# A change to a kernel

A Trainium2 kernel in Tile. Each change is traced through the code before it is run; then its result is given, and at the end why.

## The inputs

From the reference program:

~~~python
D_MODEL = 1024
BATCH = 1
SEQ = 512
DEPTH = 2
CTX_LEN = 256
GRID_W = 64
EPS = 1e-6
N_MOD = 9
D_FF = 2816
FNET_GROUPS = 4
FNET_GROUP_DIM = 128
FNET_DIM = FNET_GROUPS * FNET_GROUP_DIM
NA_HEADS = 8
NA_HEAD_DIM = 64
NA_DIM = NA_HEADS * NA_HEAD_DIM
NA_KH = 8
NA_KW = 16
AB_IN_DIM = FNET_DIM + 3 * NA_DIM
AB_OUT_DIM = FNET_DIM + NA_DIM
MLA_HEADS = 8
MLA_NOPE = 128
MLA_ROPE = 64
MLA_V = 128
MLA_Q_RANK = 384
MLA_KV_RANK = 128
MLA_IN_DIM = MLA_Q_RANK + MLA_KV_RANK + MLA_ROPE
ROPE_BASE = 10000.0
Q_BLOCK = 128
N_EVEN = (DEPTH + 1) // 2
N_ODD = DEPTH // 2
kernel_name = "hybrid_fnet_natten_mla_macaron_dit"
_drawn_inputs = setup_inputs
def setup_inputs(seed: int = 0) -> dict:
    key = jax.random.key(seed)
    ks = jax.random.split(key, 24)
    f32 = jnp.float32
    def nrm(k, shape, std):
        return jax.random.normal(k, shape, f32) * std
    return {
        "x": nrm(ks[0], (BATCH, SEQ, D_MODEL), 1.0),
        "c": nrm(ks[1], (BATCH, D_MODEL), 1.0),
        "ctx": nrm(ks[2], (BATCH, CTX_LEN, D_MODEL), 1.0),
        "c_ctx": nrm(ks[3], (D_MODEL,), 1.0),
        "ada_w": nrm(ks[4], (DEPTH, D_MODEL, N_MOD * D_MODEL), 0.5 * D_MODEL ** -0.5),
        "ada_b": nrm(ks[5], (DEPTH, N_MOD * D_MODEL), 0.02),
        "norm_g": 1.0 + nrm(ks[6], (DEPTH, 3, D_MODEL), 0.02),
        "ffn_w_gate": nrm(ks[7], (DEPTH, 2, D_MODEL, D_FF), D_MODEL ** -0.5),
        "ffn_w_up": nrm(ks[8], (DEPTH, 2, D_MODEL, D_FF), D_MODEL ** -0.5),
        "ffn_w_down": nrm(ks[9], (DEPTH, 2, D_FF, D_MODEL), D_FF ** -0.5),
        "ab_w_in": nrm(ks[10], (N_EVEN, D_MODEL, AB_IN_DIM), D_MODEL ** -0.5),
        "ab_rpb": nrm(ks[11], (N_EVEN, NA_HEADS, 2 * NA_KH - 1, 2 * NA_KW - 1), 0.1),
        "ab_w_out": nrm(ks[12], (N_EVEN, AB_OUT_DIM, D_MODEL), AB_OUT_DIM ** -0.5),
        "mla_w_in": nrm(ks[13], (N_ODD, D_MODEL, MLA_IN_DIM), D_MODEL ** -0.5),
        "mla_g_q": 1.0 + nrm(ks[14], (N_ODD, MLA_Q_RANK), 0.02),
        "mla_g_kv": 1.0 + nrm(ks[15], (N_ODD, MLA_KV_RANK), 0.02),
        "mla_w_uq": nrm(ks[16], (N_ODD, MLA_Q_RANK, MLA_HEADS * (MLA_NOPE + MLA_ROPE)), MLA_Q_RANK ** -0.5),
        "mla_w_uk": nrm(ks[17], (N_ODD, MLA_KV_RANK, MLA_HEADS * MLA_NOPE), MLA_KV_RANK ** -0.5),
        "mla_w_uv": nrm(ks[18], (N_ODD, MLA_KV_RANK, MLA_HEADS * MLA_V), MLA_KV_RANK ** -0.5),
        "mla_w_o": nrm(ks[19], (N_ODD, MLA_HEADS * MLA_V, D_MODEL), (MLA_HEADS * MLA_V) ** -0.5),
        "final_g": 1.0 + nrm(ks[20], (D_MODEL,), 0.02),
    }
def setup_inputs(seed=0):
    import zlib
    import numpy as np
    out = dict(_drawn_inputs(seed))
    spreads = {}
    factors = {'ctx': 2.76,
     'norm_g': 8.0,
     'ab_rpb': 8.0,
     'mla_g_q': 8.0,
     'mla_g_kv': 8.0,
     'final_g': 2.956}
    for name, (base, spread) in spreads.items():
        noise = np.random.default_rng([zlib.crc32(name.encode()), seed]).standard_normal(out[name].shape)
        drawn = base * np.exp(spread * noise) if base else spread * noise
        out[name] = __import__('jax').numpy.asarray(drawn.astype(out[name].dtype))
    for name, factor in factors.items():
        out[name] = (out[name] * factor).astype(out[name].dtype)
    return out
~~~

## The kernel

This version passes the check below. Parts that the changes do not touch are left out, as marked.

~~~python
from contextlib import ExitStack
import numpy as np
import concourse.bass as bass
import concourse.tile as tile
from concourse import mybir
from concourse.masks import make_identity
F32 = mybir.dt.float32
F32R = mybir.dt.float32r
AF = mybir.ActivationFunctionType
ALU = mybir.AluOpType
AX = mybir.AxisListType
P = 128
D = 1024
KD = D // P
SEQ = 512
CTX = 256
T = SEQ + CTX
FF = 2816
NF = FF // P
EPS = 1e-6
NEG = -1e30
LAT = (0, SEQ, 0)
CTXG = (SEQ, CTX, 1)
BOTH = (LAT, CTXG)
HALVES = ((0, 256, 0), (256, 256, 0))
NH = 260
NC = 130
def _program(tc, A, stages=None):
    nc = tc.nc
    es = ExitStack()
    PS = bass.MemoryType.PSUM
    def pool(name, bufs, stack=es, **kw):
        return stack.enter_context(tc.tile_pool(name=name, bufs=bufs, **kw))
# ... lines 34 to 38 left out
    ident = const.tile([P, P], F32, name="ident")
    make_identity(nc, ident)
    ones = const.tile([P, P], F32, name="ones")
    nc.vector.memset(ones, 1.0)
    eps = const.tile([P, 1], F32, name="eps")
    nc.vector.memset(eps, EPS)
    def cload(name, shape):
        t = const.tile(shape, F32, name="c_" + name)
        nc.scalar.dma_start(t, A[name])
        return t
    cond = cload("cond", [P, KD, 2])
    adab = cload("ada_b", [P, 2, 9 * KD, 2])
# ... lines 51 to 54 left out
    sc = const.tile([P, KD, 2], F32, name="sc")
    nc.scalar.activation(sc, cond, AF.Silu)
    sel = const.tile([P, KD, 4, 32], F32R, name="sel")
    nc.vector.memset(sel.bitcast(F32), 0.0)
    for q in range(4):
        nc.scalar.copy(sel[:, :, q, 0:2], sc)
        nc.vector.tensor_tensor(sel[:, :, q, 2:4], sc, sel[:, :, q, 0:2].bitcast(F32), op=ALU.subtract)
    onesel = const.tile([P, 2, 4, 32], F32R, name="onesel")
    nc.vector.memset(onesel.bitcast(F32), 0.0)
    for v in range(2):
        nc.scalar.copy(onesel[:, v, :, v:v + 1], ones[:, 0:4].rearrange("p (a b) -> p a b", b=1))
    xk = []
    for k in range(KD):
        xk.append(const.tile([P, T], F32, name=f"x{k}"))
        nc.scalar.dma_start(xk[k][:, 0:SEQ], A["xT"][k][:, 0:SEQ])
    for k in range(KD):
        nc.scalar.dma_start(xk[k][:, SEQ:T], A["xT"][k][:, SEQ:T])
    mod = [[const.tile([P, KD, 2], F32, name=f"mod{l}_{m}") for m in range(9)] for l in range(2)]
    amul = [[const.tile([P, KD, 2], F32, name=f"am{l}_{j}") for j in range(3)] for l in range(2)]
    def split(hi, lo, src):
        nc.scalar.copy(hi, src)
        nc.vector.tensor_tensor(lo, src, hi.bitcast(F32), op=ALU.subtract)
    def wload(src, cols=1024, pool=None):
        pool = pool or wp
        w = w32p.tile([P, 1024], F32, name="w32")
        nc.sync.dma_start(w[:, :cols], src)
        hi = pool.tile([P, 1024], F32R, name="whi", bufs=None if pool is wp else 2)
        lo = pool.tile([P, 1024], F32R, name="wlo", bufs=None if pool is wp else 2)
        split(hi[:, :cols], lo[:, :cols], w[:, :cols])
        return hi, lo
    def mod_done(l, m):
        j, kind = divmod(m, 3)
        if kind == 1:
            nc.vector.scalar_tensor_tensor(amul[l][j], mod[l][m], 1.0, ng[:, 3 * l + j],
                                           op0=ALU.add, op1=ALU.mult)
        if kind == 2 and j != 1:
            nc.vector.tensor_scalar(mod[l][m], mod[l][m], 0.5, None, op0=ALU.mult)
    def mod_spread(l, m, ps, ncol, tpool):
        t = tpool.tile([P, 1024], F32, name="gt")
        nc.vector.transpose(t, ps)
        tv = t.rearrange("p (n q j) -> p n q j", q=4, j=32)
        for q in range(4):
            r = slice(32 * q, 32 * q + 32)
            o = mod[l][m][r]
            nc.vector.tensor_tensor(o, tv[r, :, q, 0:2], adab[r, l, m * KD:(m + 1) * KD, :], op=ALU.add)
            if ncol == 4:
                nc.vector.tensor_tensor(o, o, tv[r, :, q, 2:4], op=ALU.add)
        mod_done(l, m)
    def gemv_first(ps_pool, tpool):
        for m in (1, 0):
            ps = ps_pool.tile([P, 1024], F32, name="bg")
            for k in range(KD):
                wh, wl = wload(A["ada_w"][0, k * P:(k + 1) * P, m * D:(m + 1) * D])
                st_ = sel[:, k].rearrange("p a b -> p (a b)")
                for half in range(2):
                    c = slice(half * 512, (half + 1) * 512)
                    nc.tensor.matmul(ps[:, c], st_, wh[:, c], start=(k == 0), stop=False)
                    nc.tensor.matmul(ps[:, c], st_, wl[:, c], start=False, stop=(k == KD - 1))
            mod_spread(0, m, ps, 4, tpool)
    def after(inst, dep):
        tc.add_manual_dep(inst.ins, dep.ins.name,
                          mybir.DependencyInfo(mybir.DependencyClass.NoSync, mybir.DependencyReason.DATA),
                          reason="order")
    def gemv(l, m, acc_pool, ps_pool, dep=None):
        acc = [acc_pool.tile([P, 1024], F32, name=f"gacc{v}") for v in range(2)]
        for k in range(KD):
            w = w32p.tile([P, 1024], F32, name="w32")
            nc.sync.dma_start(w, A["ada_w"][l, k * P:(k + 1) * P, m * D:(m + 1) * D])
            for v in range(2):
                if k == 0:
                    i = nc.vector.tensor_scalar(acc[v], w, sc[:, k, v:v + 1], None, op0=ALU.mult)
                    if dep is not None:
                        after(i, dep)
                else:
                    nc.vector.scalar_tensor_tensor(acc[v], w, sc[:, k, v:v + 1], acc[v],
                                                   op0=ALU.mult, op1=ALU.add)
        ps = ps_pool.tile([P, 1024], F32, name="bg")
        for v in range(2):
            hi = wp.tile([P, 1024], F32R, name="whi")
            lo = wp.tile([P, 1024], F32R, name="wlo")
            split(hi, lo, acc[v])
            st_ = onesel[:, v].rearrange("p a b -> p (a b)")
            for half in range(2):
                c = slice(half * 512, (half + 1) * 512)
                nc.tensor.matmul(ps[:, c], st_, hi[:, c], start=(v == 0), stop=False)
                nc.tensor.matmul(ps[:, c], st_, lo[:, c], start=False, stop=(v == 1))
        mod_spread(l, m, ps, 2, acc_pool)
    def rms_rows(srcs, n, dim, np_, sm, adder=None):
        adder = adder or nc.vector
        acc = np_.tile([P, 512], F32, name="acc")
        for i, s in enumerate(srcs):
            if i == 0:
                nc.scalar.activation(acc[:, :n], s, AF.Square)
            else:
                sq = np_.tile([P, 512], F32, name="sq")
                nc.scalar.activation(sq[:, :n], s, AF.Square)
                adder.tensor_tensor(acc[:, :n], acc[:, :n], sq[:, :n], op=ALU.add)
        nt = n // P
        pst = sm.tile([P, 512], F32, name="sm")
        for i in range(nt):
            nc.tensor.matmul(pst[:, i:i + 1], acc[:, i * P:(i + 1) * P], ones[:, 0:1], start=True, stop=True)
        st = tiny.tile([P, 12], F32, name="st")
        v, r, y = st[:, 0:nt], st[:, 4:4 + nt], st[:, 8:8 + nt]
        nc.vector.tensor_scalar(v, pst[:, 0:nt], 1.0 / dim, EPS, op0=ALU.mult, op1=ALU.add)
        nc.scalar.activation(r, pst[:, 0:nt], AF.Sqrt, scale=1.0 / dim, bias=eps)
        nc.vector.reciprocal(r, r)
        nc.vector.tensor_tensor(y, r, r, op=ALU.mult)
        nc.vector.tensor_tensor(y, y, v, op=ALU.mult)
        nc.vector.tensor_scalar(y, y, -0.5, 1.5, op0=ALU.mult, op1=ALU.add)
        nc.vector.tensor_tensor(r, r, y, op=ALU.mult)
        dg = np_.tile([P, 512], F32, name="dg", bufs=1)
        for i in range(nt):
            nc.vector.tensor_scalar(dg[:, i * P:(i + 1) * P], ident, st[:, 4 + i:5 + i], None, op0=ALU.mult)
        pb = sm.tile([P, 512], F32, name="sm")
        nc.tensor.matmul(pb[:, :n], ones, dg[:, :n], start=True, stop=True)
        return pb
    def norm(l, j, groups, hh, hl, np_, sm, adder=None):
        a = amul[l][j]
        sh = mod[l][3 * j]
        for (t0, n, v) in groups:
            pb = rms_rows([xk[k][:, t0:t0 + n] for k in range(KD)], n, D, np_, sm, adder)
            for k in range(KD):
                s = slice(t0, t0 + n)
                tmp = np_.tile([P, 512], F32, name="tmp")
                nc.vector.scalar_tensor_tensor(tmp[:, :n], xk[k][:, s], a[:, k, v:v + 1], pb[:, :n],
                                               op0=ALU.mult, op1=ALU.mult)
                nc.scalar.activation(hh[k][:, s], tmp[:, :n], AF.Identity, bias=sh[:, k, v:v + 1])
                last = nc.vector.scalar_tensor_tensor(hl[k][:, s], tmp[:, :n], sh[:, k, v:v + 1],
                                                      hh[k][:, s].bitcast(F32), op0=ALU.add, op1=ALU.subtract)
        return last
    def mm3(out, whi, wlo, xhi, xlo, first=True, last=True):
        nc.tensor.matmul(out, whi, xhi, start=first, stop=False)
        nc.tensor.matmul(out, whi, xlo, start=False, stop=False)
        nc.tensor.matmul(out, wlo, xhi, start=False, stop=last)
    def proj(ps, whi, wlo, hh, hl, groups, group_major=False):
        if group_major:
            order = [(k, g) for g in groups for k in range(KD)]
        else:
            order = [(k, g) for k in range(KD) for g in groups]
        for k, (t0, n, v) in order:
            c = slice(k * P, (k + 1) * P)
            s = slice(t0, t0 + n)
            mm3(ps[:, s], whi[:, c], wlo[:, c], hh[k][:, s], hl[k][:, s], k == 0, k == KD - 1)
    def down(acts, wts, gate, groups, sm):
        na = len(acts)
        for d in range(KD):
            c = slice(d * P, (d + 1) * P)
            pd = [sm.tile([P, 512], F32, name="sm") for _ in groups]
            for p, (t0, n, v) in zip(pd, groups):
                s = slice(t0, t0 + n)
                for i in range(na):
                    mm3(p[:, :n], wts[i][0][:, c], wts[i][1][:, c], acts[i][0][:, s], acts[i][1][:, s],
                        i == 0, i == na - 1)
                nc.vector.scalar_tensor_tensor(xk[d][:, s], p[:, :n], gate[:, d, v:v + 1], xk[d][:, s],
                                               op0=ALU.mult, op1=ALU.add)
    def hpool(stack):
        hp = pool("hp", 1, stack)
        hh = [hp.tile([P, T], F32R, name=f"hh{k}") for k in range(KD)]
        hl = [hp.tile([P, T], F32R, name=f"hl{k}") for k in range(KD)]
        return hh, hl
    def ffn(l, s, groups, parts, hooks=(), first=False):
        with ExitStack() as st:
            big = pool("big", 2, st, space=PS)
            sm = pool("sm", 4, st, space=PS)
            wx = pool("wx", 1, st)
            tp = pool("tp", 2, st)
            ap = pool("ap", 4, st)
            gp = pool("gp", 1, st)
            np_ = pool("np", 2, st)
            hh, hl = hpool(st)
            if first:
                gemv_first(big, gp)
            dep = norm(l, 2 * s, parts, hh, hl, np_, sm, nc.gpsimd)
            wi = 2 * l + s
            gate = mod[l][6 * s + 2]
            acts = {}
            hooks = dict(hooks)
            def act(i, pg, pu, grps):
                if i not in acts:
                    acts[i] = (ap.tile([P, T], F32R, name="ah"), ap.tile([P, T], F32R, name="al"))
                ah, al = acts[i]
                t0 = grps[0][0]
                n = sum(g[1] for g in grps)
                sl = slice(t0, t0 + n)
                sg = tp.tile([P, T], F32, name="sg")
                nc.scalar.activation(sg[:, :n], pg[:, sl], AF.Silu)
                a32 = tp.tile([P, T], F32, name="a32", bufs=1)
                nc.vector.tensor_tensor(a32[:, :n], sg[:, :n], pu[:, sl], op=ALU.mult)
                split(ah[:, sl], al[:, sl], a32[:, :n])
            def gu(i, g, u, grps):
                pg = big.tile([P, 1024], F32, name="bg")
                pu = big.tile([P, 1024], F32, name="bg")
                if i == 0:
                    for (t0, n, v) in parts:
                        for k in range(KD):
                            c = slice(k * P, (k + 1) * P)
                            sl = slice(t0, t0 + n)
                            for ps, w in ((pg, g), (pu, u)):
                                mm3(ps[:, sl], w[0][:, c], w[1][:, c], hh[k][:, sl], hl[k][:, sl],
                                    k == 0, k == KD - 1)
                else:
                    proj(pg, g[0], g[1], hh, hl, grps)
                    proj(pu, u[0], u[1], hh, hl, grps)
                act(i, pg, pu, grps)
            def dw(i):
                return wload(A["ffn_d"][wi, i])
            e1, e2 = NF - 2, NF - 1
            for i in range(NF - 1):
                for (l_, m_) in hooks.get(i, ()):
                    gemv(l_, m_, gp, big, dep)
                g = wload(A["ffn_gu"][wi, 0, i])
                u = wload(A["ffn_gu"][wi, 1, i])
                gu(i, g, u, groups if i < e1 else parts[:1])
                if i % 2 == 0 and i >= 2:
                    pr = (i - 2, i - 1)
                    down([acts.pop(f) for f in pr], [dw(f) for f in pr], gate, groups, sm)
            w1 = (g, u)
            w2 = (wload(A["ffn_gu"][wi, 0, e2], pool=wx), wload(A["ffn_gu"][wi, 1, e2], pool=wx))
            gu(e2, *w2, parts[:1])
            dws = [dw(e1), dw(e2)]
            down([acts[e1], acts[e2]], dws, gate, parts[:1], sm)
            gu(e1, *w1, parts[1:])
            gu(e2, *w2, parts[1:])
            down([acts[e1], acts[e2]], dws, gate, parts[1:], sm)
    def fnet_na():
        gate = mod[0][5]
        dq = [[dram.tile([P, T], F32, name=f"dq{c}_{i}") for i in range(2)] for c in range(4)]
        dk = [[dram.tile([P, T], F32, name=f"dk{c}_{i}") for i in range(2)] for c in range(4)]
# ... lines 283 to 286 left out
        with ExitStack() as s1:
            big = pool("big", 2, s1, space=PS)
            sm = pool("sm", 4, s1, space=PS)
            hh, hl = hpool(s1)
            with ExitStack() as s2:
                np_ = pool("np", 2, s2)
                norm(0, 1, BOTH, hh, hl, np_, sm, nc.gpsimd)
            with ExitStack() as s2:
                tb = pool("tb", 1, s2)
                ft = pool("ft", 1, s2)
                qp = pool("qp", 2, s2)
                cdh = tb.tile([P, 256], F32R, name="cdh")
                cdl = tb.tile([P, 256], F32R, name="cdl")
                cnh = tb.tile([P, 4, 2, NH], F32R, name="cnh")
                cnl = tb.tile([P, 4, 2, NH], F32R, name="cnl")
                cch = tb.tile([P, 2, 2, NC], F32R, name="cch")
                ccl = tb.tile([P, 2, 2, NC], F32R, name="ccl")
                def tload(hi, lo, src, cols):
                    w = w32p.tile([P, 1024], F32, name="w32")
                    nc.sync.dma_start(w[:, :cols], src)
                    split(hi, lo, w[:, :cols])
                def tables():
                    tload(cdh, cdl, A["t_cd"], 256)
                    for tt in range(4):
                        tload(cnh[:, tt].rearrange("p a b -> p (a b)"),
                              cnl[:, tt].rearrange("p a b -> p (a b)"), A["t_cn"][tt], 2 * NH)
                    tload(cch.rearrange("p t a b -> p (t a b)"), ccl.rearrange("p t a b -> p (t a b)"),
                          A["t_cc"], 4 * NC)
                def project(c, group_major=False):
                    w = wload(A["ab_in"][c])
                    p = big.tile([P, 1024], F32, name="bg")
                    proj(p, w[0], w[1], hh, hl, BOTH, group_major)
                    return p
                def qk(c, which):
                    pq = project(4 + 4 * which + c)
                    qh = qp.tile([P, T], F32R, name="qh")
                    ql = qp.tile([P, T], F32R, name="ql")
                    if which == 0:
                        nc.scalar.activation(qh, pq[:, :T], AF.Copy, scale=0.125)
                        nc.vector.scalar_tensor_tensor(ql, pq[:, :T], 0.125, qh.bitcast(F32),
                                                       op0=ALU.mult, op1=ALU.subtract)
                        for i, t in enumerate((qh, ql)):
                            tb_ = t.bitcast(F32)
                            nc.gpsimd.dma_start(dq[c][i][:, 0:384], tb_[:, 64:448])
                            nc.gpsimd.dma_start(dq[c][i][:, 384:448], tb_[:, 0:64])
                            nc.gpsimd.dma_start(dq[c][i][:, 448:768], tb_[:, 448:768])
                    else:
                        split(qh, ql, pq[:, :T])
                        for i, t in enumerate((qh, ql)):
                            nc.gpsimd.dma_start(dk[c][i], t.bitcast(F32))
                def fnet(pu):
                    uh = ft.tile([P, T], F32R, name="uh")
                    ul = ft.tile([P, T], F32R, name="ul")
                    split(uh, ul, pu[:, :T])
                    a32 = ft.tile([P, T], F32, name="a32")
                    for (base, nt, ch, cl, m, half) in ((0, 4, cnh, cnl, NH, 260), (SEQ, 2, cch, ccl, NC, 129)):
                        abh = ft.tile([P, 1024], F32R, name="abh")
                        abl = ft.tile([P, 1024], F32R, name="abl")
                        for t2 in range(nt // 2):
                            pab = sm.tile([P, 512], F32, name="sm")
# ... lines 347 to 352 left out
                        pq = [sm.tile([P, 512], F32, name="sm") for _ in range(2)]
# ... lines 354 to 358 left out
                        qs = ft.tile([P, NH], F32, name="qs")
                        nc.scalar.copy(qs[:, :m], pq[1][:, 0:m])
                        n = nt * P
                        nc.vector.tensor_tensor(a32[:, base:base + half], pq[0][:, 0:half], qs[:, 0:half],
                                                op=ALU.subtract)
                        rv = slice(259, 7, -1) if base == 0 else slice(127, 0, -1)
                        nc.vector.tensor_tensor(a32[:, base + half:base + n], pq[0][:, rv], qs[:, rv], op=ALU.add)
                    ah = ap.tile([P, T], F32R, name="ah")
                    al = ap.tile([P, T], F32R, name="al")
# ... lines 368 to 377 left out
            V = vp.tile([P, 6, 8, P], F32R, name="V")
            for half in range(2):
                wv = [wload(A["ab_v"][half, kk]) for kk in range(2)]
                for tp2 in range(3):
                    pv = sm.tile([P, 512], F32, name="sm")
                    for e in range(2):
                        tt = 2 * tp2 + e
                        ts_ = slice(tt * P, (tt + 1) * P)
                        for k in range(KD):
                            wh, wl = wv[k // 4]
                            cs = slice((k % 4) * 256, (k % 4 + 1) * 256)
                            mm3(pv[:, e * 256:(e + 1) * 256], hh[k][:, ts_], hl[k][:, ts_],
                                wh[:, cs], wl[:, cs], k == 0, k == KD - 1)
                    for e in range(2):
# ... lines 392 to 395 left out
        with ExitStack() as s3:
# ... lines 397 to 405 left out
            def stacks(c, e):
                hs = slice(64 * e, 64 * e + 64)
                q = kp.tile([P, T], F32R, name="qs")
                qb = q.bitcast(F32)
                nc.sync.dma_start(qb[hs], dq[c][0][hs])
                nc.sync.dma_start(qb[hi_h if e == 0 else lo_h], dq[c][1][hs])
                kt = kp.tile([P, T], F32R, name="kd")
                kb = kt.bitcast(F32)
                nc.sync.dma_start(kb[lo_h], dk[c][0][hs])
                nc.sync.dma_start(kb[hi_h], dk[c][0][hs])
                return q, kt
            def head(h, qs, qr, kd, kl, dst, o32):
                bt = np2.tile([P, 2, 256], F32, name="bt", bufs=2)
                nc.sync.dma_start(bt, A["na_bias"][h])
                pTh = pp.tile([P, 4, 512], F32R, name="pTh")
                pTl = pp.tile([P, 4, 512], F32R, name="pTl")
                kdc = kd[:, 0:SEQ].rearrange("p (c b) -> p c b", b=P)
                klc = kl[:, 0:SEQ].rearrange("p (c b) -> p c b", b=P)
                for b in range(4):
                    cs = slice(b, b + 2) if b < 3 else slice(0, 4, 3)
                    bs = slice(b * P, (b + 1) * P)
                    ps = ss.tile([P, 512], F32, name="ss")
# ... lines 428 to 431 left out
                    s = np2.tile([P, 256], F32, name="s")
# ... lines 433 to 439 left out
                    t = tiny.tile([P, 8], F32, name="t8")
# ... lines 441 to 443 left out
                    p = np2.tile([P, 512], F32, name="p")
# ... lines 445 to 449 left out
                    dg = np2.tile([P, P], F32, name="dg")
                    nc.vector.tensor_scalar(dg, ident, t[:, 6:7], None, op0=ALU.mult)
                    pt = tps.tile([P, 512], F32, name="tps")
# ... lines 453 to 456 left out
                ps = ss.tile([P, 512], F32, name="ss")
# ... lines 458 to 462 left out
                t = tiny.tile([P, 8], F32, name="t8")
                nc.vector.tensor_reduce(t[:, 0:2], ps.rearrange("p (b k) -> p b k", b=2), op=ALU.max, axis=AX.X,
                                        negate=True)
                p = np2.tile([P, 512], F32, name="p")
# ... lines 467 to 471 left out
                pt = tps.tile([P, 512], F32, name="tps")
                for b in range(2):
                    dg = np2.tile([P, P], F32, name="dg")
# ... lines 475 to 478 left out
                ch = pp.tile([P, 512], F32R, name="ch", bufs=1)
                cl = pp.tile([P, 512], F32R, name="cl", bufs=1)
                split(ch, cl, pt)
                po = pos.tile([P, 512], F32, name="po")
# ... lines 483 to 492 left out
                ot = op.tile([P, 512], F32, name="ot")
# ... lines 494 to 496 left out
                po = pos.tile([P, 512], F32, name="po")
# ... lines 498 to 501 left out
                ot = op.tile([P, 512], F32, name="ot")
                nc.scalar.copy(ot[dst, 0:256], po[64:128, 0:256])
                nc.vector.tensor_tensor(o32[dst, SEQ:T], po[0:64, 0:256], ot[dst, 0:256], op=ALU.add)
            def na_pair(c):
                kl = kp.tile([P, T], F32R, name="kl", bufs=2)
                o32 = op.tile([P, T], F32, name="o32")
                for e in range(2):
                    q, kt = stacks(c, e)
                    if e == 0:
                        nc.sync.dma_start(kl.bitcast(F32), dk[c][1])
                    hs = slice(64 * e, 64 * e + 64)
                    head(2 * c + e, q, hs, kt, kl, hs, o32)
                return o32
            def oact(o32):
                ah = ap.tile([P, T], F32R, name="ah")
                al = ap.tile([P, T], F32R, name="al")
                split(ah, al, o32)
                return ah, al
            def dwt(f0):
                return [wload(A["ab_out"][f0 + i]) for i in range(2)]
# ... lines 522 to 536 left out
    def mla():
# ... lines 538 to 540 left out
        with ExitStack() as st:
            cp = pool("cp", 1, st)
            kvh = cp.tile([P, T], F32R, name="kvh")
            kvl = cp.tile([P, T], F32R, name="kvl")
            krh = cp.tile([P, T], F32R, name="krh")
            krl = cp.tile([P, T], F32R, name="krl")
            cth = cp.tile([P, 6, P], F32R, name="cth")
            ctl = cp.tile([P, 6, P], F32R, name="ctl")
            sq_ = ExitStack()
            rp_ = pool("rcp", 1, sq_, side="right")
            cqh = [rp_.tile([P, SEQ], F32R, name=f"cqh{i}") for i in range(3)]
            cql = [rp_.tile([P, SEQ], F32R, name=f"cql{i}") for i in range(3)]
            cos = rp_.tile([P, SEQ], F32, name="cos")
            sin = rp_.tile([P, SEQ], F32, name="sin")
            nc.scalar.dma_start(cos, A["t_cos"])
            nc.scalar.dma_start(sin, A["t_sin"])
            def rope(dst, src, tp):
                shf = tp.tile([P, SEQ], F32, name="shf", bufs=1)
                nc.vector.stream_shuffle(shf, src, [*range(16, 32), *range(16)])
                nc.vector.tensor_tensor(shf, shf, sin, op=ALU.mult)
                nc.vector.tensor_tensor(dst, src, cos, op=ALU.mult)
                nc.vector.tensor_tensor(dst, dst, shf, op=ALU.add)
# ... lines 563 to 565 left out
            with ExitStack() as s1:
# ... lines 567 to 570 left out
                def zproj(c, grps, **kw):
                    w = wload(A["mla_in"][c])
                    p = big.tile([P, 1024], F32, name="bg")
                    proj(p, w[0], w[1], hh, hl, grps, **kw)
                    return p
                p = [zproj(i, (LAT,)) for i in range(2)]
                zq = [zp.tile([P, SEQ], F32, name=f"zq{i}") for i in range(3)]
# ... lines 578 to 581 left out
                kv32 = zp.tile([P, T], F32, name="kv32")
                nc.scalar.copy(kv32, pkv[:, :T])
                pr = zproj(4, BOTH)
                zr = zp.tile([P, T], F32, name="zr")
                nc.scalar.copy(zr, pr[:, :T])
                pb = rms_rows(zq, SEQ, 384, np_, sm, nc.gpsimd)
                for i in range(3):
                    tmp = np_.tile([P, 512], F32, name="tmp")
                    nc.vector.scalar_tensor_tensor(tmp, zq[i], gq[:, i:i + 1], pb, op0=ALU.mult, op1=ALU.mult)
                    split(cqh[i], cql[i], tmp)
                for (t0, n, v) in BOTH:
                    s = slice(t0, t0 + n)
                    pb = rms_rows([kv32[:, s]], n, 128, np_, sm)
                    nc.vector.scalar_tensor_tensor(kv32[:, s], kv32[:, s], gkv[:, 0:1], pb[:, :n],
                                                   op0=ALU.mult, op1=ALU.mult)
                split(kvh, kvl, kv32)
                kr32 = zp.tile([P, SEQ], F32, name="kr32")
# ... lines 599 to 601 left out
                ptk = big.tile([P, 1024], F32, name="bg")
# ... lines 603 to 610 left out
            with ExitStack() as s2:
                qp = pool("qp", 1, s2)
                def queries(c):
# ... lines 614 to 616 left out
                    pq = big.tile([P, 1024], F32, name="bg")
# ... lines 618 to 622 left out
                    qnh = qp.tile([P, 1024], F32R, name="qnh")
                    qnl = qp.tile([P, 1024], F32R, name="qnl")
# ... lines 625 to 627 left out
                    pr_ = sm.tile([P, 512], F32, name="sm")
# ... lines 629 to 631 left out
                    zr_ = qp.tile([P, SEQ], F32, name="zr_")
                    nc.scalar.copy(zr_, pr_)
                    r32 = qp.tile([P, SEQ], F32, name="r32")
                    rope(r32, zr_, qp)
                    qre = qa.tile([P, SEQ], F32R, name=f"qre{c}")
                    qro = qa.tile([P, SEQ], F32R, name=f"qro{c}")
                    nc.scalar.copy(qre[lo_h], r32[lo_h])
                    nc.scalar.copy(qro[hi_h], r32[hi_h])
                    nc.vector.tensor_tensor(qre[hi_h], r32[lo_h], qre[lo_h].bitcast(F32), op=ALU.subtract)
                    nc.vector.tensor_tensor(qro[lo_h], r32[hi_h], qro[hi_h].bitcast(F32), op=ALU.subtract)
                    qph = qa.tile([P, 1024], F32R, name=f"qph{c}")
                    qpl = qa.tile([P, 1024], F32R, name=f"qpl{c}")
                    for e in range(2):
                        cs = slice(e * P, (e + 1) * P)
                        es_ = slice(e * 512, (e + 1) * 512)
                        pqp = sm.tile([P, 512], F32, name="sm")
# ... lines 648 to 658 left out
            def attend(c):
                w = w32p.tile([P, 1024], F32, name="w32")
                nc.sync.dma_start(w[:, :256], A["mla_ukv"][c][:, 256:512])
                uvh = up.tile([P, 256], F32R, name="uvh")
                uvl = up.tile([P, 256], F32R, name="uvl")
# ... lines 664 to 666 left out
                for e in range(2):
                    qr = hi_h if e else lo_h
                    qs = qro if e else qre
                    ah = ap.tile([P, SEQ], F32R, name="ah")
                    al = ap.tile([P, SEQ], F32R, name="al")
                    for hb in range(2):
                        pTh = pp.tile([P, 6, 256], F32R, name="pTh")
                        pTl = pp.tile([P, 6, 256], F32R, name="pTl")
                        for b2 in range(2):
# ... lines 676 to 679 left out
                            ps = ss.tile([P, 1024], F32, name="ss")
                            for (t0, n, v) in BOTH:
                                s = slice(t0, t0 + n)
                                o = ps[:, s]
                                nc.tensor.matmul(o, qph[:, qc], kvh[:, s], start=True, stop=False)
                                nc.tensor.matmul(o, qph[:, qc], kvl[:, s], start=False, stop=False)
                                nc.tensor.matmul(o, qpl[:, qc], kvh[:, s], start=False, stop=False)
                                nc.tensor.matmul(o, qs[:, bs], krh[:, s], start=False, stop=False)
                                nc.tensor.matmul(o, qs[qr, bs], krl[qr, s], start=False, stop=True)
                            t = tiny.tile([P, 8], F32, name="t8")
                            nc.vector.tensor_reduce(t[:, 0:1], ps[:, :T], op=ALU.max, axis=AX.X)
                            nc.vector.tensor_scalar(t[:, 1:2], t[:, 0:1], -scale, None, op0=ALU.mult)
                            p = bp.tile([P, T], F32, name="p")
                            nc.scalar.activation(p, ps[:, :T], AF.Exp, bias=t[:, 1:2], scale=scale,
                                                 accum_out=t[:, 2:3])
                            nc.vector.reciprocal(t[:, 3:4], t[:, 2:3])
                            dg = bp.tile([P, P], F32, name="dg")
                            nc.vector.tensor_scalar(dg, ident, t[:, 3:4], None, op0=ALU.mult)
                            pt = tps.tile([P, 1024], F32, name="tps")
                            for i in range(6):
                                nc.tensor.matmul(pt[:, i * P:(i + 1) * P], p[:, i * P:(i + 1) * P], dg,
                                                 start=True, stop=True)
                            split(pTh[:, :, b2s], pTl[:, :, b2s], pt[:, :T].rearrange("p (a b) -> p a b", b=P))
                        po = sm.tile([P, 512], F32, name="sm")
                        for i in range(6):
                            mm3(po[:, 0:256], cth[:, i, :], ctl[:, i, :], pTh[:, i, :], pTl[:, i, :], i == 0, i == 5)
                        oh = bp.tile([P, 256], F32R, name="oh")
                        ol = bp.tile([P, 256], F32R, name="ol")
                        split(oh, ol, po[:, 0:256])
                        pv = sm.tile([P, 512], F32, name="sm")
# ... lines 710 to 713 left out
                    out.append((ah, al))
                return out
            for c in range(4):
                acts = attend(c)
                wts = [wload(A["mla_o"][2 * c + i]) for i in range(2)]
                if c < 3:
                    down(acts, wts, gate, (LAT,), sm)
                else:
                    for hv in HALVES:
                        down(acts, wts, gate, (hv,), sm)
    def final():
        with ExitStack() as st:
            sm = pool("sm", 4, st, space=PS)
            np_ = pool("np", 2, st)
            fp = pool("fp", 4, st)
            for (t0, n, v) in HALVES:
                sl = slice(t0, t0 + n)
                pb = rms_rows([xk[k][:, sl] for k in range(KD)], n, D, np_, sm, nc.gpsimd)
                for k in range(KD):
                    o = fp.tile([P, 512], F32, name="o")
                    nc.vector.scalar_tensor_tensor(o[:, :n], xk[k][:, sl], fg[:, k:k + 1], pb[:, :n],
                                                   op0=ALU.mult, op1=ALU.mult)
                    nc.sync.dma_start(A["out"][k][:, sl], o[:, :n])
    if stages and stages[0] != "f0":
        with ExitStack() as st:
            big = pool("big", 2, st, space=PS)
            gp = pool("gp", 1, st)
            for l in range(2):
                if any(x in stages for x in (("m0", "f1"), ("f2", "m1", "f3"))[l]):
                    for m in range(9):
                        gemv(l, m, gp, big)
    todo = stages or ("f0", "m0", "f1", "f2", "m1", "f3")
    if "f0" in todo:
        ffn(0, 0, BOTH, BOTH, {0: [(0, 2)], **{2 * i + 1: [(0, 2 + i)] for i in range(1, 7)}}, first=True)
    if "m0" in todo:
        fnet_na()
    if "f1" in todo:
        ffn(0, 1, BOTH, BOTH, {2 * i + 1: [(1, i)] for i in range(9)})
    if "f2" in todo:
        ffn(1, 0, BOTH, BOTH)
    if "m1" in todo:
        mla()
    if "f3" in todo:
        ffn(1, 1, (LAT,), HALVES)
    final()
    es.close()
def _perm(a):
    return a.reshape(8, 64, -1).transpose(1, 0, 2).reshape(512, -1)
def _tables():
    t = {}
    d = np.arange(128, dtype=np.float64)
    ang = 2 * np.pi * ((d[:, None] * d[None]) % 128) / 128
    t["t_cd"] = np.concatenate([np.cos(ang), np.sin(ang)], 1).astype(np.float32)
    tp = np.arange(512)
    nat = (tp % 8) * 64 + tp // 8
    ang = 2 * np.pi * ((nat[:, None] * nat[None, :NH]) % 512) / 512
    cn = np.stack([np.cos(ang), np.sin(ang)], 1) / 256.0
    t["t_cn"] = cn.reshape(4, 128, 2 * NH).astype(np.float32)
    n = np.arange(256)
    ang = 2 * np.pi * ((n[:, None] * np.arange(NC)[None]) % 256) / 256
    cc = np.stack([np.cos(ang), np.sin(ang)], 1) / np.sqrt(256.0 * 128.0)
    t["t_cc"] = cc.reshape(2, 128, 2 * NC).transpose(1, 0, 2).reshape(128, 4 * NC).astype(np.float32)
# ... lines 776 to 778 left out
    col = (nat % 64).astype(np.float32)
    ar = (row[:, None] * inv[None]).astype(np.float32)
    ac = (col[:, None] * inv[None]).astype(np.float32)
    ang = np.concatenate([ar, ar, ac, ac], 1).astype(np.float64)
    sgn = np.concatenate([-np.ones(16), np.ones(16), -np.ones(16), np.ones(16)])
# ... lines 784 to 786 left out
    t["t_sin"] = np.concatenate([sin, sin], 0)
    return t
def _na_bias(rpb):
    out = np.full((8, 128, 2, 256), NEG, np.float32)
    i = np.arange(128)
    ki = np.arange(256)
    for tb in range(2):
        if tb == 0:
            qc = 8 + i // 8
            kc = ki // 8
            start = qc - 8
        else:
            qc = np.where(i < 64, i // 8, 56 + (i - 64) // 8)
            kc = np.where(ki < 128, ki // 8, 48 + (ki - 128) // 8)
            start = np.where(i < 64, 0, 48)
        ro = (ki % 8)[None] - (i % 8)[:, None] + 7
        co = kc[None] - qc[:, None] + 15
        ok = (kc[None] >= start[:, None]) & (kc[None] < start[:, None] + 16)
        q, k = np.nonzero(ok)
        out[:, q, tb, k] = rpb[:, ro[q, k], co[q, k]]
    return out
def _colunits(w):
    r, c = w.shape
    return w.reshape(r // P, P, c // P, P).transpose(2, 1, 0, 3).reshape(c // P, P, r)
def _layout(i):
    A = {}
    f = {k: np.asarray(v, dtype=np.float32) for k, v in i.items()}
    x = np.concatenate([_perm(f["x"][0]), f["ctx"][0]], 0)
    A["xT"] = x.T.reshape(KD, P, T)
    A["cond"] = np.stack([f["c"][0].reshape(KD, P).T, f["c_ctx"].reshape(KD, P).T], -1)
    ab = f["ada_b"].reshape(2, 9 * KD, P).transpose(2, 0, 1)
# ... lines 818 to 824 left out
    A["ffn_gu"] = np.stack([np.stack([_colunits(f[n][l, s]) for n in ("ffn_w_gate", "ffn_w_up")])
                            for l in range(2) for s in range(2)])
    A["ffn_d"] = f["ffn_w_down"].reshape(4, NF, P, D)
    w = f["ab_w_in"][0]
    A["ab_in"] = _colunits(w[:, :1536])
# ... lines 830 to 843 left out
    A.update(_tables())
    return {k: np.ascontiguousarray(v) for k, v in A.items()}
def kernel(**inputs):
    import concourse.bacc as bacc
    from concourse.bass_utils import run_bass_kernel_spmd
    arrays = _layout(inputs)
    nc = bacc.Bacc("TRN2", target_bir_lowering=False, num_devices=1)
    A = {n: nc.dram_tensor("in_" + n, a.shape, F32, kind="ExternalInput").ap() for n, a in arrays.items()}
    A["out"] = nc.dram_tensor("out", (KD, P, SEQ), F32, kind="ExternalOutput").ap()
    with tile.TileContext(nc) as tc:
        _program(tc, A)
    r = run_bass_kernel_spmd(nc, [{"in_" + n: a for n, a in arrays.items()}], core_ids=[0])
    o = r.results[0]["out"].reshape(D, SEQ).T.reshape(64, 8, D).transpose(1, 0, 2).reshape(1, SEQ, D)
    return np.ascontiguousarray(o)
~~~

## The check

Each version is built for the chip and then run in the instruction-level simulator with its race detector on. The run must end, and the outputs must be finite and agree with the reference within bounds. A version can fail by a data race, a semaphore race, a deadlock, NaN or inf, wrong values, a read of memory that it has not written, or a refusal by the build. The simulator fills memory that was never written with NaN and refuses most reads of bytes that still belong to an earlier tile. Tile gives a tile its slot at its first write; tiles of one tag take their slots in the order in which the code first writes them, while other ready work may be reordered; a deadlock over slots is found when the kernel is built. The race detector takes semaphore waits and drains, with what follows from them, as order. Queue order serves between TensorE's matmuls and transposes, except in the row-tile case below; on another engine it does not order a compute instruction's write after an earlier compute instruction's read, whatever the distance. It also counts as data races, when nothing orders them, two engines on one PSUM bank and 32-partition quadrant, reads included; two matmuls from different row tiles of one tiling mode into one bank and quadrant; and two Pool instructions in which different Q7 cores both read or both write the same 16 partitions, the cores being counted from each operand's start partition. A wait on an engine's compute instruction covers its earlier compute instructions. Most reads of SBUF or PSUM bytes last written under another tensor's name are refused, padding included.

## Change 1, to the kernel above

~~~diff
--- before.py
+++ after.py
@@ -66,9 +66,9 @@
     xk = []
     for k in range(KD):
         xk.append(const.tile([P, T], F32, name=f"x{k}"))
-        nc.scalar.dma_start(xk[k][:, 0:SEQ], A["xT"][k][:, 0:SEQ])
-    for k in range(KD):
-        nc.scalar.dma_start(xk[k][:, SEQ:T], A["xT"][k][:, SEQ:T])
+    def xload(k, g):
+        sl = slice(g[0], g[0] + g[1])
+        nc.sync.dma_start(xk[k][:, sl], A["xT"][k][:, sl])
     mod = [[const.tile([P, KD, 2], F32, name=f"mod{l}_{m}") for m in range(9)] for l in range(2)]
     amul = [[const.tile([P, KD, 2], F32, name=f"am{l}_{j}") for j in range(3)] for l in range(2)]
     def split(hi, lo, src):
@@ -105,29 +105,26 @@
             ps = ps_pool.tile([P, 1024], F32, name="bg")
             for k in range(KD):
                 wh, wl = wload(A["ada_w"][0, k * P:(k + 1) * P, m * D:(m + 1) * D])
+                xload(k, LAT if m == 1 else CTXG)
                 st_ = sel[:, k].rearrange("p a b -> p (a b)")
                 for half in range(2):
                     c = slice(half * 512, (half + 1) * 512)
                     nc.tensor.matmul(ps[:, c], st_, wh[:, c], start=(k == 0), stop=False)
                     nc.tensor.matmul(ps[:, c], st_, wl[:, c], start=False, stop=(k == KD - 1))
             mod_spread(0, m, ps, 4, tpool)
-    def after(inst, dep):
-        tc.add_manual_dep(inst.ins, dep.ins.name,
-                          mybir.DependencyInfo(mybir.DependencyClass.NoSync, mybir.DependencyReason.DATA),
-                          reason="order")
-    def gemv(l, m, acc_pool, ps_pool, dep=None):
+    def gemv(l, m, acc_pool, ps_pool):
         acc = [acc_pool.tile([P, 1024], F32, name=f"gacc{v}") for v in range(2)]
         for k in range(KD):
             w = w32p.tile([P, 1024], F32, name="w32")
             nc.sync.dma_start(w, A["ada_w"][l, k * P:(k + 1) * P, m * D:(m + 1) * D])
             for v in range(2):
                 if k == 0:
-                    i = nc.vector.tensor_scalar(acc[v], w, sc[:, k, v:v + 1], None, op0=ALU.mult)
-                    if dep is not None:
-                        after(i, dep)
+                    nc.vector.tensor_scalar(acc[v], w, sc[:, k, v:v + 1], None, op0=ALU.mult)
                 else:
                     nc.vector.scalar_tensor_tensor(acc[v], w, sc[:, k, v:v + 1], acc[v],
                                                    op0=ALU.mult, op1=ALU.add)
+            if k < KD - 1:
+                yield
         ps = ps_pool.tile([P, 1024], F32, name="bg")
         for v in range(2):
             hi = wp.tile([P, 1024], F32R, name="whi")
@@ -139,6 +136,7 @@
                 nc.tensor.matmul(ps[:, c], st_, hi[:, c], start=(v == 0), stop=False)
                 nc.tensor.matmul(ps[:, c], st_, lo[:, c], start=False, stop=(v == 1))
         mod_spread(l, m, ps, 2, acc_pool)
+        yield
     def rms_rows(srcs, n, dim, np_, sm, adder=None):
         adder = adder or nc.vector
         acc = np_.tile([P, 512], F32, name="acc")
@@ -179,9 +177,8 @@
                 nc.vector.scalar_tensor_tensor(tmp[:, :n], xk[k][:, s], a[:, k, v:v + 1], pb[:, :n],
                                                op0=ALU.mult, op1=ALU.mult)
                 nc.scalar.activation(hh[k][:, s], tmp[:, :n], AF.Identity, bias=sh[:, k, v:v + 1])
-                last = nc.vector.scalar_tensor_tensor(hl[k][:, s], tmp[:, :n], sh[:, k, v:v + 1],
-                                                      hh[k][:, s].bitcast(F32), op0=ALU.add, op1=ALU.subtract)
-        return last
+                nc.vector.scalar_tensor_tensor(hl[k][:, s], tmp[:, :n], sh[:, k, v:v + 1],
+                                               hh[k][:, s].bitcast(F32), op0=ALU.add, op1=ALU.subtract)
     def mm3(out, whi, wlo, xhi, xlo, first=True, last=True):
         nc.tensor.matmul(out, whi, xhi, start=first, stop=False)
         nc.tensor.matmul(out, whi, xlo, start=False, stop=False)
@@ -212,7 +209,7 @@
         hh = [hp.tile([P, T], F32R, name=f"hh{k}") for k in range(KD)]
         hl = [hp.tile([P, T], F32R, name=f"hl{k}") for k in range(KD)]
         return hh, hl
-    def ffn(l, s, groups, parts, hooks=(), first=False):
+    def ffn(l, s, groups, parts, mods=(), first=False):
         with ExitStack() as st:
             big = pool("big", 2, st, space=PS)
             sm = pool("sm", 4, st, space=PS)
@@ -224,11 +221,15 @@
             hh, hl = hpool(st)
             if first:
                 gemv_first(big, gp)
-            dep = norm(l, 2 * s, parts, hh, hl, np_, sm, nc.gpsimd)
+            norm(l, 2 * s, parts, hh, hl, np_, sm, nc.gpsimd)
             wi = 2 * l + s
             gate = mod[l][6 * s + 2]
             acts = {}
-            hooks = dict(hooks)
+            def steps():
+                for (l_, m_) in mods:
+                    yield from gemv(l_, m_, gp, big)
+            pump = steps()
+            n_step = -(-len(mods) * KD // (NF - 3))
             def act(i, pg, pu, grps):
                 if i not in acts:
                     acts[i] = (ap.tile([P, T], F32R, name="ah"), ap.tile([P, T], F32R, name="al"))
@@ -260,17 +261,20 @@
                 return wload(A["ffn_d"][wi, i])
             e1, e2 = NF - 2, NF - 1
             for i in range(NF - 1):
-                for (l_, m_) in hooks.get(i, ()):
-                    gemv(l_, m_, gp, big, dep)
                 g = wload(A["ffn_gu"][wi, 0, i])
                 u = wload(A["ffn_gu"][wi, 1, i])
                 gu(i, g, u, groups if i < e1 else parts[:1])
+                if i > 0:
+                    for _ in range(n_step):
+                        next(pump, None)
                 if i % 2 == 0 and i >= 2:
                     pr = (i - 2, i - 1)
                     down([acts.pop(f) for f in pr], [dw(f) for f in pr], gate, groups, sm)
             w1 = (g, u)
             w2 = (wload(A["ffn_gu"][wi, 0, e2], pool=wx), wload(A["ffn_gu"][wi, 1, e2], pool=wx))
             gu(e2, *w2, parts[:1])
+            for _ in pump:
+                pass
             dws = [dw(e1), dw(e2)]
             down([acts[e1], acts[e2]], dws, gate, parts[:1], sm)
             gu(e1, *w1, parts[1:])
@@ -735,20 +739,24 @@
                                                    op0=ALU.mult, op1=ALU.mult)
                     nc.sync.dma_start(A["out"][k][:, sl], o[:, :n])
     if stages and stages[0] != "f0":
+        for k in range(KD):
+            xload(k, LAT)
+            xload(k, CTXG)
         with ExitStack() as st:
             big = pool("big", 2, st, space=PS)
             gp = pool("gp", 1, st)
             for l in range(2):
                 if any(x in stages for x in (("m0", "f1"), ("f2", "m1", "f3"))[l]):
                     for m in range(9):
-                        gemv(l, m, gp, big)
+                        for _ in gemv(l, m, gp, big):
+                            pass
     todo = stages or ("f0", "m0", "f1", "f2", "m1", "f3")
     if "f0" in todo:
-        ffn(0, 0, BOTH, BOTH, {0: [(0, 2)], **{2 * i + 1: [(0, 2 + i)] for i in range(1, 7)}}, first=True)
+        ffn(0, 0, BOTH, BOTH, [(0, m) for m in range(2, 9)], first=True)
     if "m0" in todo:
         fnet_na()
     if "f1" in todo:
-        ffn(0, 1, BOTH, BOTH, {2 * i + 1: [(1, i)] for i in range(9)})
+        ffn(0, 1, BOTH, BOTH, [(1, m) for m in range(9)])
     if "f2" in todo:
         ffn(1, 0, BOTH, BOTH)
     if "m1" in todo:
~~~

### Trace

1. The diff, hunk by hunk.
 - x loads: the 16 up-front ACT-queue DMAs become `xload(k, g)` on `nc.sync`, writing `xk[k][:, sl]`.
 - `gemv_first`: calls `xload` for each k, `LAT` when m is 1 and `CTXG` when m is 0. `after` is removed.
 - `gemv`: becomes a generator that yields after k = 0..6 and once more after `mod_spread`. Tags `w32`, `gacc0`, `gacc1`, `bg`, `whi`, `wlo`, `gt` are unchanged.
 - `norm`: no longer returns `last`.
 - `ffn`: `hooks` becomes `mods`, with `pump` and `n_step`.
 - FFN loop: the whole-gemv calls at the head of an iteration are replaced by `n_step` calls of `next(pump, None)` after `gu` for i > 0. The pump is drained after `gu(e2, ...)`.
 - Driver: the `stages` path loads x and exhausts each gemv; the f0 and f1 mods become lists.

2. x loads. Is every byte of `xk` written before `norm` reads it? `for m in (1, 0)` with k = 0..7 gives `xload(k, LAT)`, columns 0:512, on the first pass and `xload(k, CTXG)`, columns 512:768, on the second. Together they cover all 768 columns of all eight tiles. `gemv_first(big, gp)` precedes `norm(...)` in f0, and `kernel` calls `_program(tc, A)` with `stages=None`, so f0 runs. The `rms_rows` reads therefore follow writes under the same names, and Tile makes the readers wait on the DMA semaphores. This one closes.

3. Legality of the moved DMA: DRAM to SBUF, F32 to F32, 128 partitions, plain copy, on the SP queue. The Trainium skill's DMA page puts plain copies on the hardware path from SP or ACT, with casts and accumulates confined to GpSimd. No cast occurs here.

4. Removed ordering. `after` added a NoSync edge that put the first DVE op of each gemv behind the last op of `norm`. It carried no data: `acc[v]` is written from `w` and `sc`, neither of which `norm` touches. The remaining RAW and WAR edges on `gacc0`, `gacc1` and `w32` are tracked from accesses, so its removal takes away no wait that guards bytes.

5. Generator count. One `gemv` yields at k = 0, 1, ..., 6, which is seven yields, then after `mod_spread(l, m, ps, 2, acc_pool)`, an eighth. The call sequence is:
 - next 1 runs k = 0;
 - next 7 runs k = 6;
 - next 8 runs k = 7, the splits, the matmuls and `mod_spread`.

 So `mod[l][m]` is written only inside the eighth `next`.

6. `n_step = -(-len(mods) * KD // (NF - 3))`. With NF = 2816/128 = 22, the divisor is 19.
 - f0: -56 // 19 = -3, so n_step = 3.
 - f1: -72 // 19 = -4, so n_step = 4.
 - f2 and f3: 0.

 The loop has i = 0..20 and pumps for i = 1..20, giving 60 calls in f0 for 56 steps and 80 in f1 for 72. Both pumps are spent before the tail: f0 at i = 19 (57 calls) and f1 at i = 18 (72 calls). The drain loop then finds nothing to do.

7. Does each consumer of a mod entry come after its writer in f0? The gate is `gate = mod[l][6 * s + 2]`, which for l = 0, s = 0 is `mod[0][2]`. It is the first entry of `[(0, m) for m in range(2, 9)]`, so it completes at call 8.
 - i = 0: `if i > 0` is false, 0 calls.
 - i = 1: 3 calls, k = 0..2 done. `i % 2 == 0` is false, no `down`.
 - i = 2: `gu`, then 3 more calls, 6 in total, k = 0..5 done. The condition `i % 2 == 0 and i >= 2` is true, so `down([...], [...], gate, groups, sm)` is traced here.
 - i = 3: 3 more calls; the eighth call is the second of these, and `mod_spread(0, 2, ...)` first writes `mod[0][2]`.

 In the `down` at i = 2, `nc.vector.scalar_tensor_tensor(xk[d][:, s], p[:, :n], gate[:, d, v:v + 1], ...)` reads `mod[0][2]` as its pointer scalar for all eight d and both groups.

8. Is there an earlier writer of `mod[0][2]`? `mod` is created by `const.tile(...)` with no memset. `gemv_first` writes only m = 1 and m = 0. `mod_done` touches `mod[l][m]` for its own m only. `mod_done(0, 1)` writes `amul[0][0]`, a different tile. The earlier code ran `gemv(0, 2, ...)` whole at i = 0 through the hook `0: [(0, 2)]`, ahead of this `down`. No printed line of the new version replaces that writer.

9. Could the scheduler move the write ahead of the read? Dependencies follow the traced order. The reader at i = 2 is traced before the writer at i = 3, so the later write can only be ordered after the read, never supply it. No schedule makes the scale valid. The read touches bytes never written, which the simulator holds as NaN.

10. Remaining places.
 - f1: its gate is `mod[0][8]`, completed in f0 at call 56, and mods 3 to 5 for `fnet_na` also finish there. All of `mod[1]` finishes in f1 before f2 needs it.
 - PSUM: `bg` has 2 slots of two banks and `sm` 4 of one, eight banks as before. A gemv's `bg` is first written after `act` has consumed `pg` and `pu` in code order.
 - Held weights: at i = 20 `g` and `u` are kept as `w1`, but no pump step allocates `whi` there, since both pumps are spent earlier. No slot cycle is visible.

11. Weighing. The x loads, the removed edges and the slots hold up. The gate of f0's first `down` is consumed after six of the eight steps that produce it, on every schedule. The forecast is a refusal of a read of unwritten memory at that `scalar_tensor_tensor`. NaN reaching `xk` would be the later consequence of the same fault, and a build-time complaint about the unplaced tile is a lesser possibility.

Verdict before the run: it reads memory that it has not written, or goes out of bounds (chance of passing: 3 in 100).

### Result

The version read memory that it had not written, or went out of bounds.

~~~text
RuntimeError: Attempt to read data for sbuf tensor mod0_2_116 (id: 28) accessed memory that's uninitialized
~~~

## Trying a fix

Step 7 found it: `mod0_2_116` is `mod[0][2]`, the gate read by the first `down`. The test `if i > 0:` leaves six of eight steps done there. Pumping at i = 0 too supplies nine, keeping the even spread; later consumers already follow their writers.

~~~diff
--- before.py
+++ after.py
@@ -265,7 +265,6 @@
                 u = wload(A["ffn_gu"][wi, 1, i])
                 gu(i, g, u, groups if i < e1 else parts[:1])
-                if i > 0:
-                    for _ in range(n_step):
-                        next(pump, None)
+                for _ in range(n_step):
+                    next(pump, None)
                 if i % 2 == 0 and i >= 2:
                     pr = (i - 2, i - 1)
~~~

Calls 7 to 9 now fall at i = 2 before `down`, so `mod_spread(0, 2, ...)` at call 8 writes the gate first. f0 spends its 56 steps at i = 18 and f1 its 72 at i = 17, before `w1` is held. No tile is added. The remaining risk is a slot cycle at the new i = 0 steps or a fault hidden so far; each step there only borrows `w32` and fills the accumulators, so a pass is likely. Chance of passing: 88 in 100.

The patched version passed the check.

The run confirms that nine calls before the first `down` satisfy the check, with no slot cycle from the steps at i = 0; the patched version was not run on a chip. The patch cures the fault: the gate is computed before it is read. It gives up the change's pump-free i = 0, in f1 as well as f0. The printed code shows no other place to mend.

## Why change 1 failed

The rule comes from the code and the message: the instruction that writes a value must be traced before the instruction that reads it. In the passing kernel the hook `0: [(0, 2)]` ran that gemv whole at i = 0, before the same `down`. A chip would be harmed too: by the code, the FFN output that the first `down` adds to `xk` would be scaled by whatever SBUF held (not run).

The trace in hindsight. The forecast was right. Step 7 decided it, and steps 8 and 9 closed the escapes: no earlier writer, and a later write cannot supply an earlier read. The message settles the doubt left in step 11, between a refused read and a build complaint: the read was refused. The patched version keeps the new x loads, still has no `after` edge, and passes with its slot use, which agrees with steps 2, 4 and 10.

To carry over. When work that ran whole at one point is cut into steps spread over the iterations of a loop, count the steps completed before the first consumer of each result, and compare with the step that does the final write.
